# A change to a kernel

A Trainium2 kernel in raw Bass. Each change is traced through the code before it is run; then its result is given, and at the end why.

## The inputs

From the reference program:

~~~python
D_MODEL = 2048
BATCH = 1
SEQ = 256
DEPTH = 1
HEAD_DIM = 128
N_SB_HEADS = 8
N_NSA_HEADS = 8
N_NSA_KV = 2
NSA_GROUP = N_NSA_HEADS // N_NSA_KV
SB_WIDTH = N_SB_HEADS * HEAD_DIM
NSA_WIDTH = N_NSA_HEADS * HEAD_DIM
KV_WIDTH = N_NSA_KV * HEAD_DIM
MIX_WIDTH = SB_WIDTH + NSA_WIDTH
N_GATES = 3 * N_NSA_HEADS
IN_SPLITS = (SB_WIDTH, SB_WIDTH, SB_WIDTH, NSA_WIDTH, KV_WIDTH, KV_WIDTH, KV_WIDTH, KV_WIDTH, KV_WIDTH, KV_WIDTH, N_GATES)
IN_COLS = sum(IN_SPLITS)
Q_BLOCK = 128
CMP_BLOCK = 32
CMP_STRIDE = 16
CMP_HIDDEN = 256
SEL_BLOCK = 64
N_SELECT = 16
SEL_Q_CHUNK = 32
WINDOW = 512
N_BUCKETS = 32
MAX_DISTANCE = 128
PEER_HEADS = 8
PEER_N_KEYS = 128
PEER_N_EXPERTS = PEER_N_KEYS * PEER_N_KEYS
PEER_D_KEY = 256
PEER_TOPK = 16
PEER_TOKEN_CHUNK = 128
EPS = 1e-6
NEG = -1e30
BIG = 1e30
kernel_name = 'hybrid_sb_nsa_peer_layer'
_drawn_inputs = setup_inputs
def setup_inputs(seed: int = 0) -> dict:
    key = jax.random.key(seed)
    ks = jax.random.split(key, 19)
    f32 = jnp.float32
    L = DEPTH
    def nrm(k, shape, scale):
        return jax.random.normal(k, shape, f32) * scale
    def gain(k, shape):
        return 1.0 + 0.02 * jax.random.normal(k, shape, f32)
    return {
        'x': nrm(ks[0], (BATCH, SEQ, D_MODEL), 1.0),
        'norm1_g': gain(ks[1], (L, D_MODEL)),
        'w_in': nrm(ks[2], (L, D_MODEL, IN_COLS), D_MODEL ** -0.5),
        'cmp_pe': nrm(ks[3], (L, CMP_BLOCK, HEAD_DIM), 0.2),
        'cmp_k_w1': nrm(ks[4], (L, CMP_BLOCK * HEAD_DIM, CMP_HIDDEN), (CMP_BLOCK * HEAD_DIM) ** -0.5),
        'cmp_k_w2': nrm(ks[5], (L, CMP_HIDDEN, HEAD_DIM), CMP_HIDDEN ** -0.5),
        'cmp_v_w1': nrm(ks[6], (L, CMP_BLOCK * HEAD_DIM, CMP_HIDDEN), (CMP_BLOCK * HEAD_DIM) ** -0.5),
        'cmp_v_w2': nrm(ks[7], (L, CMP_HIDDEN, HEAD_DIM), CMP_HIDDEN ** -0.5),
        'q_norm_g': gain(ks[8], (L, HEAD_DIM)),
        'k_norm_g': gain(ks[9], (L, HEAD_DIM)),
        'rel_bias_table': nrm(ks[10], (N_BUCKETS, N_NSA_HEADS), 0.5),
        'sb_out_g': gain(ks[11], (L, SB_WIDTH)),
        'nsa_out_g': gain(ks[12], (L, NSA_WIDTH)),
        'w_out': nrm(ks[13], (L, MIX_WIDTH, D_MODEL), MIX_WIDTH ** -0.5),
        'norm2_g': gain(ks[14], (L, D_MODEL)),
        'peer_w_query': nrm(ks[15], (L, D_MODEL, PEER_HEADS * PEER_D_KEY), D_MODEL ** -0.5),
        'peer_sub_keys': nrm(ks[16], (L, PEER_HEADS, 2, PEER_N_KEYS, PEER_D_KEY // 2), (PEER_D_KEY // 2) ** -0.5),
        'peer_expert_u': nrm(ks[17], (L, PEER_N_EXPERTS, D_MODEL), D_MODEL ** -0.5),
        'peer_expert_v': nrm(ks[18], (L, PEER_N_EXPERTS, D_MODEL), 0.5),
    }
def setup_inputs(seed=0):
    import zlib
    import numpy as np
    out = dict(_drawn_inputs(seed))
    spreads = {}
    factors = {'q_norm_g': 3.388,
     'k_norm_g': 3.317,
     'sb_out_g': 28.928,
     'nsa_out_g': 29.453,
     'norm2_g': 16.037}
    for name, (base, spread) in spreads.items():
        noise = np.random.default_rng([zlib.crc32(name.encode()), seed]).standard_normal(out[name].shape)
        drawn = base * np.exp(spread * noise) if base else spread * noise
        out[name] = jnp.asarray(drawn.astype(out[name].dtype))
    for name, factor in factors.items():
        out[name] = (out[name] * factor).astype(out[name].dtype)
    return out
~~~

## The kernel

This version passes the check below. Parts that the changes do not touch are left out, as marked.

~~~python
from contextlib import ExitStack
import numpy as np
import concourse.bass as bass
from concourse import mybir
ALU = mybir.AluOpType
ACT = mybir.ActivationFunctionType
F32 = mybir.dt.float32
F32R = mybir.dt.float32r
U32 = mybir.dt.uint32
AX_X = mybir.AxisListType.X
P = 128
T = 256
D = 2048
TT = T // P
KC = D // P
# ... lines 16 to 26 left out
NKEYS = 128
TOPK = 16
HP = 2 * NH
NE = NKEYS * NKEYS
# ... lines 31 to 35 left out
RAW = 4
SPLIT = 2
STEP = 1024
CHUNK = 512
W_IN_CHUNKS = COL_GATE // CHUNK
STEPS_PER_CHUNK = D * CHUNK // P // STEP
TAIL_STEPS = 2
TAIL_K = KC // TAIL_STEPS
W_CHUNKS = D // CHUNK
# ... lines 45 to 71 left out
BIG = 128 * T
# ... lines 73 to 78 left out
HEADS = TT * NH
# ... lines 80 to 93 left out
LAST_STEPS = 1
PICKS = HEADS * TOPK
def place_of(n):
    return n // NH, n % NH
def parts_at(n, k):
    if n == 0:
        return [p for p in (2 * (k - 4), 2 * (k - 4) + 1) if 0 <= p < 10]
    return [k] if k < 10 else []
# ... lines 102 to 114 stand in the diff
GROUPS = P // GROUP_TOKENS
TURN_0, GROUP_0, GROUP_EVERY, TURN_1 = 133, 140, 3, 246
DENSE_PLACES, DENSE_EARLY = 4, 1
SEAM_HOT = 3
SEAM = sorted([(i, "dve", i) for i in range(GROUPS) if i % 3] + [(i + 2, "pe", i) for i in range(GROUPS) if i % 2])
SEAM_V = {(e, i): V_BESIDE + n for n, (_, e, i) in enumerate(SEAM)}
# ... lines 121 to 126 stand in the diff
    return (m - EARLY_ROWS) % RING if m < U_WIDE else NARROW[(m - U_WIDE) % len(NARROW)]
def before_in_place(m):
    return max((f for f in range(m) if u_place(f) == u_place(m)), default=-1)
def uses_of_place(m):
    return sum(u_place(f) == u_place(m) for f in range(m + 1))
def v_place(k):
    return k % V_FIRST_PLACES if k < V_BESIDE else (k - V_BESIDE) % V_PLACES
def v_before(k):
# ... lines 135 to 137 left out
def v_until(m):
    return max(0, m - V_FROM + 1) // 4
def v_at(m):
    return range(v_until(m - 1), v_until(m))
def group_at(m):
    i, rest = divmod(m - GROUP_0, GROUP_EVERY)
    return i if rest == 0 and 0 <= i < GROUPS else None
def v_on_pe(k):
    return k < V_BESIDE or (k < V_AFTER and SEAM[k - V_BESIDE][1] == "pe")
def pe_adds(k):
    return sum(v_on_pe(f) for f in range(k))
def dve_adds(k):
    return k - pe_adds(k)
def used_count(n):
    return USED_ORDER.index(n) + 1 if n < QUERY_CYCLED else n + 1
# ... lines 153 to 159 left out
def layer(nc, x, norm1_g, w_in, cmp_pe, cmp_k_w1, cmp_k_w2, cmp_v_w1, cmp_v_w2, q_norm_g, k_norm_g,
          rel_bias_table, sb_out_g, nsa_out_g, w_out, norm2_g, peer_w_query, peer_sub_keys,
          peer_expert_u, peer_expert_v, onehot, out):
    with ExitStack() as ctx:
        at_sbuf = {}
        def sb(name, shape, dt=F32):
            at_sbuf[name] = (nc.sbuf_base + 31) // 32 * 32
            return ctx.enter_context(nc.sbuf_tensor(name, shape, dt))
        sems = {}
        def sem(name):
            if name not in sems:
                sems[name] = ctx.enter_context(nc.semaphore(name))
            return sems[name]
        bias_dram = nc.dram_tensor("bias_dram", [NH, SHIFTS, BIAS_W + 1], F32, kind="Internal").ap()
        big = sb("big", [P, BIG])
# ... lines 175 to 177 left out
        assert at_sbuf["split_lo"] == at_sbuf["split_hi"] + 4 * SPLIT * STEP
        spare = nc.alloc_sbuf_tensor_at("spare", [P, RAW, STEP], F32, offset=at_sbuf["split_hi"])
        ht = sb("ht", [P, KC, 2 * T], F32R)
        more_rows = nc.alloc_sbuf_tensor_at("more_rows", [P, OLD_HT, D], F32, offset=at_sbuf["ht"])
# ... lines 182 to 184 left out
        pick_row = sb("pick_row", [P, PICKS], U32)
        pick_exp = sb("pick_exp", [P, PICKS])
        pick_dot = sb("pick_dot", [P, PICKS])
        pick_keys = sb("pick_keys", [P, 2, PICKS])
        picks_t = sb("picks_t", [P, 3, P])
        pick_act = sb("pick_act", [P, PICKS])
        pick_w = sb("pick_w", [P, PICKS])
# ... lines 192 to 195 left out
        psf = ps[:, :, :].rearrange("p b n -> p (b n)")
        at = [0]
        def tiny(n):
            at[0] += n
            assert at[0] <= 320
# ... lines 201 to 220 left out
        at_big = [0]
        def part(n, at=None):
            a = at_big[0] if at is None else at
            at_big[0] = a + n
            assert a + n <= BIG
            return big[:, a:a + n]
        X = part(TT * D).rearrange("p (t d) -> p t d", t=TT)
        A_PROJ = TT * D
        PROJ = part(TT * IN_COLS).rearrange("p (t n) -> p t n", t=TT)
        MIX = part(TT * D).rearrange("p (t d) -> p t d", t=TT)
        A_XN = A_PROJ + TT * IN_COLS + TT * D
        XN = part(TT * D).rearrange("p (t d) -> p t d", t=TT)
# ... lines 233 to 240 left out
        A_QT = at_big[0]
# ... lines 242 to 245 left out
        neg_tri, neg_ones, before = part(P), part(P), part(P)
        cmp_p = KVC.rearrange("p b g n -> p (b g n)")[:, 0:16 * NC]
        SQ = big[:, A_QT:A_QT + 2048]
        SQK = big[:, A_QT + 2048:A_QT + 3072]
        gain_rows = MIX[:, 0, 1536:1536 + P]
        HG = big[:, A_XN:A_XN + CMP_HIDDEN]
        HGT = big[:, A_XN + 512:A_XN + 768].rearrange("p (f n) -> p f n", f=2)
        KCV = big[:, A_XN + 768:A_XN + 1280].rearrange("p (v g n) -> p v g n", v=2, g=NG)
        KCT = big[:, A_XN + 1280:A_XN + 1312].rearrange("p (g n) -> p g n", g=NG)
        KSQ = big[:, A_XN + 1312:A_XN + 1568].rearrange("p (g n) -> p g n", g=NG)
        GATES_T = big[0:N_GATES, A_XN + 1312:A_XN + 1568]
# ... lines 257 to 263 left out
        PQT = part(HP * T, A_PROJ).rearrange("p (w n) -> p w n", w=HP)
# ... lines 265 to 267 left out
        gain_row2 = part(D)
        ring = [part(D) for _ in range(2)]
        ring_rest = part(STEP)
        assert at_big[0] <= A_XN
        ring += [more_rows[:, i, :] for i in range(OLD_HT)]
        ring += [key_rows, gain_row2]
        head_s = part(2 * NKEYS, A_XN + TT * D).rearrange("p (s n) -> p s n", s=2)
# ... lines 275 to 281 left out
        head_ab = part(2 * TOPK).bitcast(U32).rearrange("p (s k) -> p s k", s=2)
        head_abf = part(2 * TOPK).rearrange("p (s k) -> p s k", s=2)
        A_X1T = BIG - KC * T - RAW * STEP
        assert at_big[0] <= A_X1T
        x1t = part(KC * T, A_X1T).rearrange("p (k n) -> p k n", k=KC)
        ahead = part(RAW * STEP).rearrange("p (s n) -> p s n", s=RAW)
        assert at_sbuf["raw"] == at_sbuf["big"] + 4 * BIG and at_sbuf["split_hi"] == at_sbuf["raw"] + 4 * RAW * STEP
        dense0 = nc.alloc_sbuf_tensor_at("dense0", [P, NKEYS, P], F32, offset=at_sbuf["big"] + 4 * A_X1T)
        dense1 = part(NKEYS * P, A_PROJ).rearrange("p (a t) -> p a t", a=NKEYS)
# ... lines 291 to 296 stand in the diff
        assert at_big[0] <= A_X1T
        v_rows = nc.alloc_sbuf_tensor_at("v_rows", [P, OLD_HT * D], F32, offset=at_sbuf["ht"])
        head_eq = sb("head_eq", [P, 2, TOPK, TOPK])
        x_rows = x.rearrange("b (t p) d -> p (b t) d", p=P)
        out_rows = out.rearrange("b (t p) d -> p (b t) d", p=P)
        win_k = w_in[0].rearrange("(k p) n -> p k n", p=P)
        wout_k = w_out[0].rearrange("(k p) n -> p k n", p=P)
        wq_k = peer_w_query[0].rearrange("(k p) n -> p k n", p=P)
        u_table, v_table = peer_expert_u[0], peer_expert_v[0]
        raw_loaded = [sem(f"raw_loaded{i}") for i in range(RAW)]
        cmp_loaded = {n: sem(f"cmp_loaded_{n}") for n in CMP_PLACES if n[:3] != "raw"}
        hi_done, split_done, split_free = sem("hi_done"), sem("split_done"), sem("split_free")
        acc_free = sem("acc_free")
        cmp_used = sem("cmp_used")
        out_stored = sem("out_stored")
        gathered = [sem(f"gathered{i}") for i in range(RING)]
        v_gathered = [sem(f"v_gathered{i}") for i in range(V_PLACES)]
        dense_loaded = [sem(f"dense_loaded{i}") for i in range(DENSE_PLACES)]
        head_step, dotted, added, pe_added = sem("head_step"), sem("dotted"), sem("added"), sem("pe_added")
        token_made, group_moved, dense_used = sem("token_made"), sem("group_moved"), sem("dense_used")
# ... lines 317 to 322 stand in the diff
            if n < QUERY_CYCLED:
                return "ring" + str(n - QUERY_FIRST)
            i = (n - QUERY_CYCLED) % QUERY_CYCLE
            return ("raw", "spare", "ahead")[i // RAW] + str((0, 2, 1, 3)[i % RAW] if i // RAW == 1 else i % RAW)
        def query_place(n):
            k, i = query_name(n)[:-1], int(query_name(n)[-1])
            if k == "pqt":
                return PQT[:, 4 * i:4 * i + 4, :].rearrange("p w n -> p (w n)")
            if k == "rest":
# ... lines 332 to 340 left out
        def v_row(k):
            o = OLD_HT * D - (v_place(k) + 1) * V_ROW
            return v_rows[:, o:o + V_ROW]
# ... lines 344 to 362 left out
        def score_at(head, s):
            o = head % 2 * 2 * NKEYS + s * NKEYS
            return ps[:, 6 + head % 4 // 2, o:o + NKEYS]
# ... lines 366 to 369 left out
        def _(sp):
# ... lines 371 to 375 left out
            def chunk(src_k, c, signal, first):
                for s in range(STEPS_PER_CHUNK):
                    if first is not None or s >= RAW:
                        sp.wait_ge(signal, (0 if first is None else first) + s - (RAW if first is None else 0) + 1)
                    load(s % RAW, src_k[:, 2 * s:2 * s + 2, bass.ds(c * CHUNK, CHUNK)], (2, CHUNK))
            def load_x(q):
                v = slice(q * CHUNK, (q + 1) * CHUNK)
                sp.dma_start(X[:, :, v], x_rows[:, :, v]).then_inc(sem(f"x_loaded{q}"), 16)
            def load_w(s):
                load(s, win_k[:, 2 * s:2 * s + 2, 0:CHUNK], (2, CHUNK))
# ... lines 386 to 393 left out
            for src, row, n in ((norm2_g[0], G_NORM2, 16), (sb_out_g[0], G_MIX, 8),
                                (nsa_out_g[0], G_MIX + 8, 8), (q_norm_g[0], G_Q, 1), (k_norm_g[0], G_K, 1)):
                sp.dma_start(gain_rows[row:row + n, :], src.rearrange("(a n) -> a n", n=P)).then_inc(sem("gains_loaded"), 16)
# ... lines 397 to 399 left out
            for s in range(RAW, STEPS_PER_CHUNK):
                sp.wait_ge(split_done, SP_IN + s - RAW + 1)
                load(s % RAW, win_k[:, 2 * s:2 * s + 2, 0:CHUNK], (2, CHUNK))
            sp.dma_start(W_TAIL, win_k[:, :, COL_GATE:IN_COLS]).then_inc(sem("tail_loaded"), 16)
            for v, w2 in enumerate((cmp_k_w2, cmp_v_w2)):
# ... lines 405 to 407 left out
            def load_query(n):
                c, q = divmod(n, STEPS_PER_CHUNK)
                if c:
                    src, a = wq_k[:, 2 * q:2 * q + 2, c * CHUNK:(c + 1) * CHUNK], 2
# ... lines 412 to 437 left out
            for s in range(9, CMP_STEPS):
                sp.wait_ge(cmp_used, CMP_PLACES.index(CMP_PLACES[s]) // 2 * 2 + 2)
                load_cmp(s)
            for p, (c, n) in enumerate(OUT_ORDER):
# ... lines 442 to 448 left out
                if p == 9:
                    sp.wait_ge(sem("nsa_out"), 1)
                    sp.dma_start(SK, peer_sub_keys[0].rearrange("h s n d -> n (h s) d")).then_inc(sem("keys_loaded"), 16)
                    sp.dma_start(gain_row2, norm2_g.broadcast_to([P, D])).then_inc(sem("gain_row_loaded"), 16)
# ... lines 453 to 464 left out
            sp.wait_ge(dotted, PICKS)
            for a in range(NKEYS):
                if a == DENSE_EARLY:
                    sp.wait_ge(token_made, TT * P)
                if a >= DENSE_PLACES:
                    sp.wait_ge(dense_used, a - DENSE_PLACES + 1)
                sp.dma_start(dense_rows[:, a % DENSE_PLACES, :], dense_src[:, a, V_ROW:D]).then_inc(dense_loaded[a % DENSE_PLACES], 16)
            for h in range(2):
                v = slice(h * V_ROW // 2, (h + 1) * V_ROW // 2)
                sp.wait_ge(sem("half_added"), h + 1)
                sp.dma_start(out_rows[:, 1, v], X[:, 1, v]).then_inc(out_stored, 16)
            for t in range(TT):
                v = slice(V_ROW + t * CHUNK, D)
                sp.wait_ge(sem("dense_out"), t + 1)
                sp.dma_start(out_rows[:, t, v], X[:, t, v]).then_inc(out_stored, 16)
            sp.wait_ge(out_stored, 16 * 6)
        @block.gpsimd
        def _(pool):
# ... lines 483 to 520 left out
            def v_gather(k):
                f = v_before(k)
                if f < 0:
                    pool.wait_ge(dotted, U_WIDE if v_place(k) < V_FIRST_PLACES else PICKS - len(NARROW) + 4)
                elif v_on_pe(f):
                    pool.wait_ge(pe_added, pe_adds(f) + 1)
                else:
                    pool.wait_ge(added, dve_adds(f) + 1)
# ... lines 529 to 554 left out
        def _(act):
# ... lines 556 to 563 left out
            def hi_steps(uses0, n0, a, b):
                for s in range(a, b):
                    loaded_at(s % RAW, uses0 + (s // RAW + 1))
                    act.wait_ge(split_free, n0 + s + 1)
                    act.activation(split_hi[:, s % SPLIT, :], raw[:, s % RAW, :], ACT.Copy).then_inc(hi_done, 1)
# ... lines 569 to 577 left out
            def scale_rows(n, src, a=0, b=D, r=1):
                act.wait_ge(sem("inverse_rms"), n)
                act.activation(XN[:, 1, a:b], src[:, 1, a:b], ACT.Copy, scale=rstd[:, r:r + 1]).then_inc(sem("rows_normed"), 1)
# ... lines 581 to 587 left out
            act.activation(split_hi[:, 0, 0:CHUNK], raw[:, 0, 0:CHUNK], ACT.Copy).then_inc(sem("first_hi"), 1)
            act.activation(split_hi[:, 0, CHUNK:STEP], raw[:, 0, CHUNK:STEP], ACT.Copy).then_inc(hi_done, 1)
# ... lines 590 to 596 left out
            for h in range(2):
                hi_steps(RAW_IN // RAW, SP_IN, 5 + h, 6 + h)
                v = slice(h * (D // 2), (h + 1) * (D // 2))
                act.activation(XN[:, 1, v], X[:, 1, v], ACT.Square, accum_out=x_sums[:, 1, h:h + 1]).then_inc(sem("x_squares"), 1)
            hi_steps(RAW_IN // RAW, SP_IN, 7, STEPS_PER_CHUNK)
            act.wait_ge(sem("gains_turned"), 1)
            act.activation(gain_cols[:, KC:G_ALL], ps[:, 6, KC:G_ALL], ACT.Copy).then_inc(sem("gains_ready"), 1)
# ... lines 604 to 606 left out
            for n in range(BESIDE_STEPS):
                g = FIRST_BESIDE * STEPS_PER_CHUNK + n
                if n >= SPLIT:
                    loaded(act, g % RAW, RAW_IN + g)
                    act.wait_ge(split_free, SP_IN + g + 1)
                    act.activation(split_hi[:, g % SPLIT, :], raw[:, g % RAW, :], ACT.Copy).then_inc(hi_done, 1)
                b = n // 12
                if n % 12 == 1:
                    act.wait_ge(sem("sb_products"), SB_PRODUCTS * b + SB_TURNED)
                    act.activation(QKT[:, :, 0:T], ps[:, 4:8, 0:T], ACT.Copy, scale=SCALE).then_inc(sem("sb_acts"), 1)
# ... lines 617 to 629 left out
            for s in range(TAIL_STEPS):
                act.wait_ge(split_free, SP_TAIL + s + 1)
                act.activation(split_hi[:, s, 0:TAIL_K * N_GATES], tail_raw[:, s * TAIL_K * N_GATES:(s + 1) * TAIL_K * N_GATES], ACT.Copy).then_inc(hi_done, 1)
            act.wait_ge(split_free, SP_OUT + 2)
            act.activation(GATES_T, ps[0:N_GATES, 2, 0:T], ACT.Copy).then_inc(sem("gates_ready"), 1)
# ... lines 635 to 658 left out
            def round_turned(r):
# ... lines 660 to 662 left out
                act.activation(T2r[:, r % 4, :], ps[:, 2 + r % 2, 0:3 * P], ACT.Copy).then_inc(sem("ns_pt"), 1)
            def slc_out(r):
                act.wait_ge(sem("ns_pv"), r + 1)
                act.wait_ge(sem("ns_coef"), r // 2 + 1)
                for t in range(TT):
                    act.activation(MIX[:, t, 1024 + r * HD:1024 + (r + 1) * HD], ps[:, 4, t * P:(t + 1) * P],
                                   ACT.Copy, scale=round_coef[:, r, t:t + 1]).then_inc(sem("slc_out"), 1)
# ... lines 670 to 676 left out
            act.activation(HGT.rearrange("p f n -> p (f n)"), ps[:, 7, CMP_HIDDEN:2 * CMP_HIDDEN], ACT.Copy).then_inc(sem("cmp_acts"), 1)
            round_exp(0)
            for i in range(ROUNDS + 1):
# ... lines 680 to 688 left out
                if i in (6, 8, 10, 12):
                    j = (i - 6) // 2
                    act.wait_ge(sem("cmp_products"), CMP_P_TURNED + 2 * j)
                    act.activation(PCT[0:NC, 4 * j:4 * j + 4, :].rearrange("p b n -> p (b n)"), ps[0:NC, 7, :], ACT.Copy).then_inc(sem("cmp_acts"), 1)
# ... lines 693 to 697 left out
            scale_rows(6, MIX, D // 2, D, 3)
# ... lines 699 to 702 left out
            def x1_columns(c):
                act.wait_ge(sem("x1_turned1"), c + 1)
                for k in range(4 * c, 4 * c + 4):
                    o = 5 * 512 + k % 4 * P
                    ins = act.activation(x1t[:, k, P:T], psf[:, o:o + P], ACT.Copy, scale=gain_cols[:, G_NORM2 + k:G_NORM2 + k + 1])
                ins.then_inc(sem("x1t_ready1"), 1)
            for p in range(8, len(OUT_ORDER)):
                if p >= 12:
                    hi_out(p)
                if p in (14, 16):
# ... lines 713 to 715 left out
                    act.activation(SKT[:, half * NH:(half + 1) * NH, :].rearrange("p w n -> p (w n)"), psf[:, b * 512:(b + 2) * 512],
                                   ACT.Copy).then_inc(sem("keys_ready"), 1)
            def query_out(c):
                act.wait_ge(query_used, (c + 1) * STEPS_PER_CHUNK)
                act.activation(PQT[:, 4 * c:4 * c + 4, :].rearrange("p w n -> p (w n)"), psf[:, 4 * 512:6 * 512], ACT.Copy).then_inc(sem("pq_ready"), 1)
# ... lines 721 to 730 left out
            def pick_diag(m):
                if m % TOPK == 0 or m >= V_BESIDE:
# ... lines 733 to 736 left out
                act.activation(diag[:, j % DIAGS, :], ident[:, :], ACT.Copy, scale=pick_w[:, m:m + 1]).then_inc(sem("diag_made"), 1)
            for h in range(2):
                act.wait_ge(sem("first_queries"), h + 1)
                act.activation(PQT[:, 2 * h:2 * h + 2, 0:P], ps[:, 2 * h, 0:2 * P].rearrange("p (w n) -> p w n", w=2), ACT.Copy).then_inc(sem("pq_first"), 1)
# ... lines 741 to 743 left out
            act.activation(PQT[:, 0:4, P:T], ps[:, 1, :].rearrange("p (w n) -> p w n", w=4), ACT.Copy).then_inc(sem("pq_first"), 1)
            act.wait_ge(sem("inverse_rms"), 7)
            head_exp(0)
            def picks_here(o, n, scale=1.0):
                act.activation(picks_t[:, o:o + n, :].rearrange("p s n -> p (s n)"), psf[:, TURN_BANK * 512 + o * P:TURN_BANK * 512 + (o + n) * P],
                               ACT.Copy, scale=scale).then_inc(sem("picks_here"), 1)
            def hot_first(i):
# ... lines 751 to 759 left out
                for j in range(GROUP_TOKENS):
                    token = i * GROUP_TOKENS + j
                    v = hot0[:, 0, j, :]
                    act.activation(v, v, ACT.Copy, scale=picks_t[:, 2, token:token + 1]).then_inc(sem("hot_act"), 1)
            def hot_weights(i):
                act.wait_ge(sem("hot_pair"), 2 * i + 1)
                for j in range(GROUP_TOKENS):
                    v = hot1[:, i % SEAM_HOT, 0, j, :]
                    token = i * GROUP_TOKENS + j
                    act.activation(v, v, ACT.Copy, scale=picks_t[:, 2, token:token + 1]).then_inc(sem("hot_act"), 1)
            def group_out(t, i):
                act.wait_ge(token_made, t * P + (i + 1) * GROUP_TOKENS)
                act.activation(dense_w[t][:, :, i * GROUP_TOKENS:(i + 1) * GROUP_TOKENS],
                               ps[:, 3 + i % 2, :].rearrange("p (j a) -> p a j", j=GROUP_TOKENS), ACT.Copy).then_inc(group_moved, 1)
            for m in range(PICKS):
# ... lines 775 to 783 left out
                if m == TURN_0 + 1:
                    act.wait_ge(sem("picks_turned"), 1)
                    picks_here(0, 1, 1.0 / NKEYS)
# ... lines 787 to 789 left out
                if i is not None:
# ... lines 791 to 793 left out
                if m == TURN_1 + 1:
                    group_out(0, GROUPS - 1)
                    act.wait_ge(sem("picks_turned"), 2)
                    picks_here(0, 1, 1.0 / NKEYS)
                    picks_here(1, 1)
                for p in v_at(m):
                    pick_diag(p)
            head_gelu(HEADS - 1)
            act.wait_ge(sem("picks_turned"), 3)
            picks_here(2, 1)
            act.wait_ge(sem("picks_here"), 5)
            for i in range(GROUPS):
                hot_weights(i)
                if i:
                    group_out(1, i - 1)
# ... lines 809 to 817 stand in the diff
            act.wait_ge(sem("dense_copied"), 1)
            act.dma_start(out_rows[:, 1, v], X[:, 1, v]).then_inc(out_stored, 16)
        @block.vector
        def _(dve):
            dve_step = sem("dve_step")
            steps = [0]
            def link(ins):
                steps[0] += 1
                ins.then_inc(dve_step, 1)
# ... lines 827 to 829 left out
            def lo(slot, n, width=STEP):
                dve.wait_ge(hi_done, n + 1)
                dve.tensor_tensor(split_lo[:, slot % SPLIT, 0:width], raw[:, slot, 0:width],
                                  split_hi[:, slot % SPLIT, 0:width].bitcast(F32), ALU.subtract).then_inc(split_done, 1)
# ... lines 834 to 838 left out
            def squares(src, dst, dump=None):
                if dump is None:
                    dump = XN[:, 0, 0:src.shape[1]]
                return dve.tensor_tensor_reduce(dump, src, src, 1.0, 0.0, ALU.mult, ALU.add, dst)
            def scale_rows(src, a=0, b=D, r=0):
                dve.tensor_scalar(XN[:, 0, a:b], src[:, 0, a:b], rstd[:, r:r + 1], None, ALU.mult).then_inc(sem("rows_normed"), 1)
            def turned_lo(use, gain0, k0=0, k1=KC):
                for k in range(k0, k1):
# ... lines 847 to 849 left out
                    dve.scalar_tensor_tensor(out=ht[:, k, T:2 * T], in0=psf[:, o:o + T],
                                             scalar=gain_cols[:, gain0 + k:gain0 + k + 1],
                                             in1=ht[:, k, 0:T].bitcast(F32), op0=ALU.mult,
                                             op1=ALU.subtract).then_inc(sem("ht_lo"), 1)
            def bank_pair(parity, width):
                return ps[:, 2 * parity:2 * parity + 2, 0:width]
            def to_proj(c, parity, n_end):
                dve.wait_ge(split_free, n_end + 2)
                for t in range(TT):
                    ins = dve.tensor_scalar(PROJ[:, t, bass.ds(c * CHUNK, CHUNK)], ps[:, 2 * parity + t, 0:CHUNK], x_rstd[:, t:t + 1],
# ... lines 860 to 863 left out
            for j, signal, made in ((0, sem("first_hi"), sem("first_lo")), (1, hi_done, split_done)):
                v = slice(j * CHUNK, (j + 1) * CHUNK)
                dve.wait_ge(signal, 1)
                dve.tensor_tensor(split_lo[:, 0, v], raw[:, 0, v], split_hi[:, 0, v].bitcast(F32), ALU.subtract).then_inc(made, 1)
# ... lines 868 to 885 left out
            def k_squares():
                for b, col in enumerate((COL_KSLC, COL_KWIN)):
# ... lines 888 to 890 left out
            def nsa_sums(a, b):
                link(dve.tensor_reduce(nssq[:, a:b], big[:, A_QT + a * HD:A_QT + b * HD].rearrange("p (h d) -> p h d", d=HD), AX_X, ALU.add))
# ... lines 893 to 899 left out
            def k_norm():
                dve.wait_ge(sem("inverse_rms"), norms[0])
                for b, col in enumerate((COL_KSLC, COL_KWIN)):
# ... lines 903 to 907 left out
            def blocks():
                pe = gain_cols[:, G_PE:G_ALL].unsqueeze(2).broadcast_to([P, CMP_BLOCK, NC])
                dve.wait_ge(sem("blocks_cleared"), 2)
                for v in range(2):
                    for g in range(NG):
                        src = KVC[:, v, g, :]
                        windows = bass.AP(tensor=src.tensor, offset=src.offset, ap=[list(src.ap[0]), [1, CMP_BLOCK], [CMP_STRIDE, NC]])
# ... lines 915 to 950 left out
            dve.tensor_scalar(x_rstd, ssq[:, 0:TT], 1.0 / D, EPS, ALU.mult, ALU.add).then_inc(sem("mean_square"), 1)
# ... lines 952 to 992 left out
            dve.tensor_copy(KVC.rearrange("p b g n -> p (b g n)"), psf[:, 6 * 512:8 * 512]).then_inc(sem("kvc_ready"), 1)
            for s in range(TAIL_STEPS):
                dve.wait_ge(hi_done, SP_TAIL + s + 1)
                w = TAIL_K * N_GATES
                dve.tensor_tensor(split_lo[:, s, 0:w], tail_raw[:, s * w:(s + 1) * w],
                                  split_hi[:, s, 0:w].bitcast(F32), ALU.subtract).then_inc(split_done, 1)
# ... lines 999 to 1010 left out
            dve.tensor_scalar(rstd[:, 0:TT], ssq[:, 0:TT], 2.0 / D, EPS, ALU.mult, ALU.add).then_inc(sem("mean_square"), 1)
# ... lines 1012 to 1018 left out
            dve.tensor_scalar(KT.rearrange("p b g n -> p (b g n)"), psf[:, 2 * 512:4 * 512], gain_cols[:, G_K:G_K + 1], -SCALE, ALU.mult, ALU.mult).then_inc(sem("k_ready"), 1)
# ... lines 1020 to 1047 left out
            def cmp_step(i):
# ... lines 1049 to 1061 left out
                if i == 3:
# ... lines 1063 to 1070 left out
                    dve.tensor_tensor(cpr, cpr, row_max.unsqueeze(2).broadcast_to([P, 16, NC]), ALU.subtract).then_inc(sem("cmp_vectors"), 1)
# ... lines 1072 to 1104 left out
            dve.tensor_scalar(rstd[:, TT:2 * TT], ssq[:, TT:2 * TT], 2.0 / D, EPS, ALU.mult, ALU.add).then_inc(sem("mean_square"), 1)
# ... lines 1106 to 1111 left out
            def to_x1(c):
                dve.wait_ge(split_free, SP_OUT + OUT_ORDER.index((c, STEPS_PER_CHUNK - 1)) + 1 + 2)
# ... lines 1114 to 1119 left out
            def x1_mean_square(t):
                link(dve.tensor_reduce(ssq[:, t:t + 1], x1_ssq[:, t * W_CHUNKS:(t + 1) * W_CHUNKS], AX_X, ALU.add))
                norms[0] += 1
                dve.tensor_scalar(rstd[:, t:t + 1], ssq[:, t:t + 1], 1.0 / D, EPS, ALU.mult, ALU.add).then_inc(sem("mean_square"), 1)
            def x1_gained(c, t):
                v = slice(c * CHUNK, (c + 1) * CHUNK)
                dve.tensor_tensor(XN[:, t, v], X[:, t, v], gain_row2[:, v], ALU.mult).then_inc(sem("rows_gained"), 1)
# ... lines 1127 to 1241 left out
            def first_keys(v, scores):
# ... lines 1243 to 1248 left out
                step(dve.tensor_scalar(head_topf[:, 0, v], head_topi[:, 0, v], float(NKEYS), None, ALU.mult))
# ... lines 1250 to 1258 left out
            def pick_dot_of(m):
                row = row_here(dve, m)
                dve.tensor_tensor_reduce(row, row, XN[:, place_of(m // TOPK)[0], :], 1.0, 0.0, ALU.mult, ALU.add,
# ... lines 1262 to 1286 left out
            def v_add(k):
                t = place_of(k // TOPK)[0]
                row = v_here(dve, k)
                if dve_adds(k):
                    dve.wait_ge(added, dve_adds(k))
                if k == PICKS - 1:
                    for h in range(2):
                        v = slice(h * V_ROW // 2, (h + 1) * V_ROW // 2)
                        dve.scalar_tensor_tensor(out=X[:, t, v], in0=row[:, v], scalar=pick_w[:, k:k + 1], in1=X[:, t, v],
                                                 op0=ALU.mult, op1=ALU.add).then_inc(sem("half_added"), 1)
                    return
                v = X[:, t, 0:V_ROW]
                dve.scalar_tensor_tensor(out=v, in0=row, scalar=pick_w[:, k:k + 1], in1=v, op0=ALU.mult, op1=ALU.add).then_inc(added, 1)
            def tile_out(n):
                dve.wait_ge(pe_added, pe_adds(PICKS))
                dve.wait_ge(added, n)
                v = X[:, 0, 0:V_ROW]
                dve.tensor_tensor(v, v, psf[:, 0:V_ROW], ALU.add).then_inc(sem("out_ready"), 1)
                dve.wait_ge(sem("out_ready"), 1)
# ... lines 1306 to 1313 left out
            assert first_step[0] == FIRST_READ
# ... lines 1315 to 1324 left out
            dve.tensor_tensor(pick_exp[:, 0:TOPK], head_best, head_best[:, 0:1].broadcast_to([P, TOPK]), ALU.subtract).then_inc(sem("first_exp"), 1)
# ... lines 1326 to 1332 left out
            for m in range(PICKS):
# ... lines 1334 to 1341 left out
                if i is not None:
                    if i == 0:
                        dve.wait_ge(sem("picks_here"), 2)
                    hot_a(i)
            dve.wait_ge(dotted, PICKS)
            dve.wait_ge(sem("picks_here"), 4)
            hot_pair(0)
            weigh(HEADS - 1)
            dve.wait_ge(sem("head_weighted"), HEADS)
            for i in range(1, GROUPS):
# ... lines 1352 to 1358 stand in the diff
            dve.wait_ge(dense_used, NKEYS)
            for t in range(TT):
                v = X[:, t, V_ROW + t * CHUNK:D]
                o = DENSE_AT[t] + t * CHUNK
                dve.tensor_tensor(v, v, psf[:, o:DENSE_AT[t] + V_DENSE], ALU.add).then_inc(sem("dense_out"), 1)
        @block.tensor
        def _(pe):
            def turn_rows(use, normed, k0=0, k1=KC):
                pe.wait_ge(sem("rows_normed"), normed)
                for k in range(k0, k1):
                    for t in range(TT):
                        o = turned_at(use, k) + t * P
                        ins = pe.transpose(psf[:, o:o + P], XN[:, t, k * P:(k + 1) * P], ident[:, :])
                    if k % 2:
                        ins.then_inc(sem("rows_turned"), 1)
            def gemm_step(acc, slot, ks, width, n, halves=False):
                if not halves:
                    pe.wait_ge(split_done, n + 1)
                for j, k in enumerate(ks):
# ... lines 1378 to 1381 left out
                    for t in range(TT):
                        h_h = ht[:, k, t * P:(t + 1) * P]
                        h_l = ht[:, k, T + t * P:T + (t + 1) * P]
# ... lines 1385 to 1390 left out
            def gemm_chunk(ch, parity, n0, use):
                pe.wait_ge(acc_free, ch + 1)
                acc = [ps[:, 2 * parity + t, :] for t in range(TT)]
                for s in range(STEPS_PER_CHUNK):
                    if parity == 0:
                        rows_turned_lo(use, s)
                    gemm_step(acc, s % SPLIT, (2 * s, 2 * s + 1), CHUNK, n0 + s)
# ... lines 1398 to 1401 left out
            def sb_turn(b):
                for h in range(4):
                    for s, col in enumerate((COL_QSB, COL_KSB)):
                        ins = turn_head(4 + h, s * T, col + (4 * b + h) * HD)
                ins.then_inc(sem("sb_products"), 1)
            def sb_scores(b):
                pe.wait_ge(sem("sb_acts"), SB_ACTS * b + SB_Q)
                pe.wait_ge(sem("sb_vectors"), SB_VECTORS * b + SB_K)
                for h in range(4):
                    pe.matmul(ps[:, 4 + h, 0:T], QKT[:, h, T:T + P], QKT[:, h, 0:T], start=True, stop=False, skip_group_check=True)
                    ins = pe.matmul(ps[:, 4 + h, T:T + P], QKT[:, h, T + P:2 * T], QKT[:, h, P:T], start=False, stop=False, skip_group_check=True)
                ins.then_inc(sem("sb_products"), 1)
            def sb_cumsum(b):
                pe.wait_ge(sem("sb_vectors"), SB_VECTORS * b + SB_SOFTPLUS)
                for h in range(4):
                    pe.matmul(ps[:, 4 + h, 0:T], neg_tri[:, :], T2[:, h, 0:T], start=False, stop=False, skip_group_check=True)
                    pe.matmul(ps[:, 4 + h, P:T], neg_ones[:, :], T2[:, h, T:T + P], start=False, stop=False, skip_group_check=True)
                    ins = pe.matmul(ps[:, 4 + h, T:T + P], neg_tri[:, :], T2[:, h, T:T + P], start=False, stop=True, skip_group_check=True)
# ... lines 1420 to 1429 left out
            def compress(a, b):
                if a == 0:
                    pe.wait_ge(sem("blocks_ready"), 2 * NG)
                for s in range(a, b):
# ... lines 1434 to 1438 left out
                    for j in range(CMP_L):
                        l = CMP_L * s + j
                        o = j % 2 * CMP_HIDDEN
                        for v in range(2):
                            ins = pe.matmul(ps[64 * v:64 * v + 64, 7, 0:CMP_HIDDEN], BLK[:, v, l, :],
                                            here[v][:, j // 2, o:o + CMP_HIDDEN],
                                            start=l == 0, stop=l == CMP_BLOCK - 1, skip_group_check=True)
# ... lines 1446 to 1458 left out
            pe.transpose(psf[:, 0:KC], gain_rows[G_NORM1:G_NORM1 + KC, :], ident[0:KC, 0:KC]).then_inc(sem("gain1_turned"), 1)
            def turn_x(q):
                pe.wait_ge(sem(f"x_loaded{q}"), 16)
                for k in range(4 * q, 4 * q + 4):
                    for t in range(TT):
                        o = turned_at(0, k) + t * P
                        ins = pe.transpose(psf[:, o:o + P], X[:, t, k * P:(k + 1) * P], ident[:, :])
# ... lines 1466 to 1643 left out
            def turn_keys(half):
                b = 4 if half else 2
                for w in range(NH):
                    ins = pe.transpose(psf[:, b * 512 + w * P:b * 512 + (w + 1) * P], SK[:, half * NH + w, :], ident[:, :])
                ins.then_inc(sem("keys_turned"), 1)
            def turn_x1(c, t):
# ... lines 1650 to 1655 left out
                for k in range(4 * c, 4 * c + 4):
                    o = (4 + t) * 512 + k % 4 * P
                    ins = pe.transpose(psf[:, o:o + P], X[:, t, k * P:(k + 1) * P], ident[:, :])
                ins.then_inc(sem(f"x1_turned{t}"), 1)
            def out_tile(p, t, js=range(2)):
                c, n = OUT_ORDER[p]
                pe.wait_ge(split_done, SP_OUT + p + 1)
                for j in js:
                    k = 2 * n + j
                    w_h = split_hi[:, p % SPLIT, j * CHUNK:(j + 1) * CHUNK]
                    w_l = split_lo[:, p % SPLIT, j * CHUNK:(j + 1) * CHUNK]
                    h_h = ht[:, k, t * P:(t + 1) * P]
                    h_l = ht[:, k, T + t * P:T + (t + 1) * P]
# ... lines 1669 to 1690 left out
            def first_queries(h, t, bank, k0=0, k1=KC):
                for k in range(k0, k1):
# ... lines 1693 to 1697 left out
                    for w in range(2):
                        o = k % HEAD_K * 2 * HD + w * HD
                        a = (2 * h * t + w) * P
                        ins = pe.matmul(ps[:, bank, a:a + P], query_place(n)[:, o:o + HD], x1t[:, k, t * P:(t + 1) * P],
                                        start=k == 0 and w == 0 and not (t and h), stop=k == KC - 1, skip_group_check=True)
# ... lines 1703 to 1705 left out
            def queries(c, n):
# ... lines 1707 to 1710 left out
                for j in range(2):
                    k = 2 * n + j
                    for w in range(4):
                        o = j * CHUNK + w * HD
                        acc = ps[:, 4 + w // 2, w % 2 * T:(w % 2 + 1) * T]
                        ins = pe.matmul(acc, query_place(m)[:, o:o + HD], x1t[:, k, :], start=k == 0 and w % 2 == 0, stop=k == KC - 1, skip_group_check=True)
# ... lines 1717 to 1732 left out
            def pick_add(k):
                row = v_here(pe, k)
# ... lines 1735 to 1738 left out
                for c in range(0, V_ROW, CHUNK):
                    w = min(CHUNK, V_ROW - c)
                    ins = pe.matmul(psf[:, c:c + w], diag[:, j % DIAGS, :], row[:, c:c + w], start=k == 0, stop=j == pe_adds(PICKS) - 1)
                ins.then_inc(pe_added, 1)
            def turn_picks(t, parts):
                for o in parts:
                    v = slice(t * TILE_PICKS, (t + 1) * TILE_PICKS)
# ... lines 1746 to 1748 left out
            def group(t, i):
                if t * GROUPS + i >= 2:
                    pe.wait_ge(group_moved, t * GROUPS + i - 1)
                if t:
                    pe.wait_ge(sem("hot_pair"), 2 * (i + 1))
                else:
                    pe.wait_ge(sem("hot_act"), 2 * (i + 1) * GROUP_TOKENS)
                for j in range(GROUP_TOKENS):
                    if t:
                        pe.wait_ge(sem("hot_act"), 2 * P + i * GROUP_TOKENS + j + 1)
# ... lines 1759 to 1764 stand in the diff
                    for c in range(0, V_DENSE, CHUNK):
                        o, w = DENSE_AT[t] + c, min(CHUNK, V_DENSE - c)
                        ins = pe.matmul(psf[:, o:o + w], dense_w[t][:, a, :], row[:, c:c + w], start=a == 0, stop=a == NKEYS - 1,
                                        skip_group_check=True)
                ins.then_inc(dense_used, 1)
            def add_x1():
                pe.matmul(ps[:, 6, :], ident[:, :], X[:, 1, V_ROW:V_ROW + CHUNK], start=False, stop=False, skip_group_check=True)
            out_tile(len(OUT_ORDER) - 1, 0).then_inc(sem("last_out"), 1)
# ... lines 1773 to 1792 left out
            for m in range(PICKS):
# ... lines 1794 to 1804 left out
                if i is not None:
# ... lines 1806 to 1813 left out
            for i in range(GROUPS):
# ... lines 1815 to 1817 left out
            pe.wait_ge(group_moved, TT * GROUPS)
            for a in range(NKEYS):
# ... lines 1820 to 1825 left out
def kernel(**inputs):
# ... lines 1827 to 1839 left out
    args.append(nc.dram_tensor("out_0", (1, T, D), _mybir.dt.float32, kind="ExternalOutput").ap())
# ... lines 1841 to 1843 left out
~~~

## The check

Each version is built for the chip and then run in the instruction-level simulator with its race detector on. The run must end, and the outputs must be finite and agree with the reference within bounds. A version can fail by a data race, a semaphore race, a deadlock, NaN or inf, wrong values, a read of memory that it has not written, or a refusal by the build. The simulator fills memory that was never written with NaN and refuses most reads of bytes that still belong to an earlier tile. The race detector takes semaphore waits and drains, with what follows from them, as order. Queue order serves between TensorE's matmuls and transposes, except in the row-tile case below; on another engine it does not order a compute instruction's write after an earlier compute instruction's read, whatever the distance. It also counts as data races, when nothing orders them, two engines on one PSUM bank and 32-partition quadrant, reads included; two matmuls from different row tiles of one tiling mode into one bank and quadrant; and two Pool instructions in which different Q7 cores both read or both write the same 16 partitions, the cores being counted from each operand's start partition. A wait on an engine's compute instruction covers its earlier compute instructions. Most reads of SBUF or PSUM bytes last written under another tensor's name are refused, padding included.

## Change 1, to the kernel above

~~~diff
--- before.py
+++ after.py
@@ -102,13 +102,13 @@
 RING = 8
 EARLY, EARLY_ROWS = 6, 12
 OLD_HT = 4
-U_WIDE = 108
+U_WIDE = 90
 NARROW = (2, 3, 0, 1, 6, 7)
 WEIGHED = 2
-V_ROW = 1152
+V_ROW = 1024
 V_DENSE = D - V_ROW
-V_FROM, V_BESIDE = 112, 36
-V_FIRST_PLACES, V_PLACES = 3, 7
+V_FROM, V_BESIDE = 96, 40
+V_FIRST_PLACES, V_PLACES = 4, 5
 DIAGS = 4
 TILE_PICKS = NH * TOPK
 GROUP_TOKENS = 4
@@ -121,6 +121,12 @@
 V_AFTER = V_BESIDE + len(SEAM)
 TURN_BANK = 5
 DENSE_AT = (4 * 512, 6 * 512)
+HI_PLACES, HI_BEHIND = 3, 4
+SPLIT_BLOCKS = [a for a in range(HI_BEHIND, NKEYS) if a % 5 in (1, 2, 4)]
+SPLIT_AHEAD = 2
+OUT_0_AT = 62
+def split_after(n):
+    return [a for a in SPLIT_BLOCKS if max(0, a - SPLIT_AHEAD) * (PICKS - V_AFTER) // NKEYS == n]
 def u_place(m):
     if m < EARLY_ROWS:
         return RING - EARLY + m % EARLY
@@ -291,6 +297,11 @@
         dense_w = (dense0, dense1)
         dense_rows = part(DENSE_PLACES * V_DENSE).rearrange("p (s n) -> p s n", s=DENSE_PLACES)
         assert A_XN <= at_big[0] - DENSE_PLACES * V_DENSE and at_big[0] <= A_X1T
+        at_rows = at_big[0] - DENSE_PLACES * V_DENSE
+        dense_lo = nc.alloc_sbuf_tensor_at("dense_lo", [P, DENSE_PLACES, V_DENSE], F32R, offset=at_sbuf["big"] + 4 * at_rows)
+        dense_hi = nc.alloc_sbuf_tensor_at("dense_hi", [P, HI_PLACES, V_DENSE], F32R, offset=at_sbuf["ht"])
+        assert HI_PLACES * V_DENSE + V_PLACES * V_ROW <= OLD_HT * D
+        both_w = nc.alloc_sbuf_tensor_at("both_w", [P, TT, A_X1T - A_PROJ], F32R, offset=at_sbuf["big"] + 4 * A_PROJ)
         hot0 = ring_rest.rearrange("p (s j n) -> p s j n", s=2, j=GROUP_TOKENS)
         hot_at = at_big[0] - (DENSE_PLACES - DENSE_EARLY) * V_DENSE
         hot1 = part(SEAM_HOT * 2 * GROUP_TOKENS * P, hot_at).rearrange("p (i s j n) -> p i s j n", i=SEAM_HOT, s=2, j=GROUP_TOKENS)
@@ -317,6 +328,9 @@
         query_loaded = {n: sem(f"query_loaded_{n}") for n in
                         [k + str(i) for k in ("ahead", "raw", "spare", "ring") for i in range(RAW)] + ["pqt1", "pqt2", "pqt3", "rest0"]}
         query_used = sem("query_used")
+        dense_high, dense_split = sem("dense_high"), sem("dense_split")
+        def w_at(w, a):
+            return w[:, :, a * P:(a + 1) * P]
         def query_name(n):
             if n < QUERY_FIRST:
                 return ("ahead0", "ahead1", "ahead2", "ahead3", "pqt1", "pqt2", "pqt3", "rest0")[n]
@@ -809,9 +823,16 @@
                 if ("pe", i) in SEAM_V:
                     pick_diag(SEAM_V["pe", i])
             group_out(1, GROUPS - 1)
-            act.wait_ge(sem("out_ready"), 1)
-            act.wait_ge(added, dve_adds(TILE_PICKS))
-            act.dma_start(out_rows[:, 0, 0:V_ROW], X[:, 0, 0:V_ROW]).then_inc(out_stored, 16)
+            act.wait_ge(group_moved, TT * GROUPS)
+            for r, a in enumerate(SPLIT_BLOCKS):
+                act.wait_ge(dense_loaded[a % DENSE_PLACES], 16 * (a // DENSE_PLACES + 1))
+                act.wait_ge(dense_used, a - HI_BEHIND + 1)
+                act.activation(dense_hi[:, r % HI_PLACES, :], dense_rows[:, a % DENSE_PLACES, :], ACT.Copy).then_inc(dense_high, 1)
+                act.activation(w_at(both_w, a - HI_BEHIND), w_at(both_w, a).bitcast(F32), ACT.Copy).then_inc(dense_high, 1)
+                if a == OUT_0_AT:
+                    act.wait_ge(sem("out_ready"), 1)
+                    act.wait_ge(added, dve_adds(TILE_PICKS))
+                    act.dma_start(out_rows[:, 0, 0:V_ROW], X[:, 0, 0:V_ROW]).then_inc(out_stored, 16)
             act.wait_ge(dense_used, NKEYS)
             v = slice(V_ROW, V_ROW + CHUNK)
             act.activation(X[:, 1, v], ps[:, 6, :], ACT.Copy).then_inc(sem("dense_copied"), 1)
@@ -1352,7 +1373,16 @@
                 hot_pair(i)
                 if ("dve", i) in SEAM_V:
                     v_add(SEAM_V["dve", i])
+            def split_low(a):
+                r = SPLIT_BLOCKS.index(a)
+                dve.wait_ge(dense_high, 2 * r + 1)
+                dve.tensor_tensor(dense_lo[:, a % DENSE_PLACES, :], dense_rows[:, a % DENSE_PLACES, :],
+                                  dense_hi[:, r % HI_PLACES, :].bitcast(F32), ALU.subtract).then_inc(dense_split, 1)
+                dve.wait_ge(dense_high, 2 * r + 2)
+                dve.tensor_tensor(w_at(both_w, a), w_at(both_w, a).bitcast(F32), w_at(both_w, a - HI_BEHIND).bitcast(F32), ALU.subtract).then_inc(dense_split, 1)
             for k in range(V_AFTER, PICKS):
+                for a in split_after(k - V_AFTER):
+                    split_low(a)
                 if k == V_AFTER + V_PLACES:
                     tile_out(dve_adds(k))
                 v_add(k)
@@ -1759,6 +1789,19 @@
                     hot = hot1[:, i % SEAM_HOT, :, j, :] if t else hot0[:, :, j, :]
                     pe.matmul(ps[:, 3 + i % 2, j * P:(j + 1) * P], hot[:, 1, :], hot[:, 0, :], start=True, stop=True).then_inc(token_made, 1)
             def dense(a):
+                if a in SPLIT_BLOCKS:
+                    r = SPLIT_BLOCKS.index(a)
+                    pe.wait_ge(dense_split, 2 * r + 2)
+                    hi, low = dense_hi[:, r % HI_PLACES, :], dense_lo[:, a % DENSE_PLACES, :]
+                    for t in range(TT):
+                        w_hi, w_low = w_at(both_w, a - HI_BEHIND)[:, 1 - t, :], w_at(both_w, a)[:, 1 - t, :]
+                        for w, row in ((w_hi, hi), (w_hi, low), (w_low, hi)):
+                            for c in range(0, V_DENSE, CHUNK):
+                                o = DENSE_AT[t] + c
+                                last = a == NKEYS - 1 and w is w_low
+                                ins = pe.matmul(psf[:, o:o + CHUNK], w, row[:, c:c + CHUNK], start=False, stop=last, skip_group_check=True)
+                    ins.then_inc(dense_used, 1)
+                    return
                 pe.wait_ge(dense_loaded[a % DENSE_PLACES], 16 * (a // DENSE_PLACES + 1))
                 row = dense_rows[:, a % DENSE_PLACES, :]
                 for t in range(TT):
~~~

### Trace

1. The hunks in order.
- Constants: `U_WIDE` 90, `V_ROW` 1024 (so `V_DENSE` = 1024), `V_FROM, V_BESIDE` 96, 40, `V_FIRST_PLACES, V_PLACES` 4, 5.
- New `HI_PLACES` 3, `HI_BEHIND` 4, `SPLIT_BLOCKS`, `SPLIT_AHEAD`, `OUT_0_AT` 62, `split_after`.
- Three float32r aliases: `dense_lo` over `dense_rows` in `big`, `dense_hi` over `ht`, `both_w` over `dense1` and `dense0`.
- Semaphores `dense_high`, `dense_split`; helper `w_at`.
- ScalarE: two copies per split block; the store of tile 0 moves under `a == OUT_0_AT`.
- VectorE: `split_low` between the `v_add` calls.
- TensorE: `dense(a)` gets a three-product float32r branch into banks 4 to 7.

2. Counts. `GROUPS` = 32. `SEAM` has 21 "dve" and 16 "pe" entries, 37 in all, so `V_AFTER` = 77 and `PICKS - V_AFTER` = 179. `v_until(255)` = 160 // 4 = 40 = `V_BESIDE`; the old values gave 144 // 4 = 36, so the relation holds. `SPLIT_BLOCKS` = 4, 6, 7, 9, 11, 12, 14, …, 126, 127. 62 % 5 = 2, so the store is issued and `out_stored` still reaches 96. `split_after` places a = 4 at n = 2, a = 62 at n = 83, a = 127 at n = 174, all below 179: every block is split once.

3. Geometry. `A_X1T` = 32768 − 4096 − 4096 = 24576, `A_PROJ` = 4096. `both_w` rows are 20480 long: index 0 starts at `dense1`, index 1 at 24576, which is `dense0`. The `1 - t` index therefore picks `dense_w[t]`. Index 1 runs to float 45056 of `big`, beyond `dense0`'s end at 40960, but `w_at` reaches only column 16384. `dense_rows` follows `dense1` at 20480 and ends at 24576, meeting both asserts exactly. 3·1024 + 5·1024 = 8192 meets the `ht` assert exactly. `hot_at` = 21504, and `hot1` takes 3072 floats up to 24576. No new space is allocated.

4. Does `dense_hi` collide with `v_rows`? `dense_hi` covers floats 0 to 3072 of `ht`. `v_row` place 4 starts at 8192 − 5·1024 = 3072, so the two touch without overlap. Older gathers into `more_rows[0]` and `[1]` were read by dots; VectorE waits `dotted >= PICKS` before `hot_pair(0)`, which precedes tile 1's tokens and `group_moved` = 64, which ScalarE now waits for. That chain orders the old reads before the copy.

5. Early V places against the ring. Four first places cover floats 4096 to 8192, which is `more_rows[2]`, `[3]`, ring 4 and 5; `NARROW` omits exactly those. Place 4 lies in ring 3 and waits `dotted >= PICKS - 6 + 4` = 254. With `U_WIDE` = 90, (m − 90) % 6 = 1 gives last m = 253, met at count 254. The wait is tight but sufficient. First gathers wait `dotted >= 90`, covering all wide uses.

6. Slots of `dense_hi`. Trip r overwrites slot r % 3, last read by block `SPLIT_BLOCKS[r-3]`. From a = 9 on (9 after 4, 11 after 6, 12 after 7) that block is a − 5. `act.wait_ge(dense_used, a - HI_BEHIND + 1)` means block a − 4 is complete, and with it a − 5 in TensorE order. VectorE's read of that slot preceded `dense_split`, which TensorE waited for. The slot is free.

7. Weight slot a − 4. The same wait covers TensorE's read of block a − 4's own weights or its low part. That slot is never a high slot of another block, since only block a maps to it. VectorE's write of the low part there (when a − 4 is split) precedes `dense_split` and so `dense_used`. VectorE's overwrite of `w_at(both_w, a)` waits `dense_high >= 2r+2`, after ScalarE's read.

8. `dense_lo` in place. `dense_high >= 2r+1` orders the write after ScalarE's read of the row and, through ScalarE's `dense_loaded` wait, after the DMA. The next load into the place waits `dense_used >= a + 1`. Each new semaphore has one incrementing engine in queue order, so the counts are unambiguous.

9. Deadlock. `tile_out` runs at n = 5, before block 62's split at n = 83, so `out_ready` is met. `dve_adds(128)` = 128 − 56 = 72 is reached once k = 127 (n = 50) is added, also earlier. `tile_out` waits `pe_added >= 56`; splits for a = 4 (n = 2) and a = 6 (n = 5, issued before `tile_out`) need `dense_used` 1 and 3, which TensorE gives after the groups, and the last `pick_diag` is before ScalarE's new loop. Gathers for `v_add` wait only on earlier adds and, at place 4's first use, on `dotted` (step 5). The place of `add_x1` in TensorE's loop is left out. No cycle appears.

10. PSUM. Tile 0 takes banks 4 and 5, tile 1 banks 6 and 7, each chunk 512 columns, one bank. Block 0 is unsplit and carries `start=True`; split blocks use `start=False`; block 127 sets `stop` on its last product. `pick_add` now needs only banks 0 and 1. The `Sum` w_hi·hi + w_hi·low + w_low·hi drops only low·low.

11. Who writes the bytes that ScalarE first reads as `both_w`? The read is `w_at(both_w, a).bitcast(F32)` at a = 4: floats 4608 to 4736 of `big` for index 0, and `dense0[:, 4, :]` for index 1. The writer is `group_out`: `act.activation(dense_w[t][:, :, i * GROUP_TOKENS:...], ...)`, where `dense0` is its own tensor from `alloc_sbuf_tensor_at("dense0", ...)` and `dense1` is a view of `big`. No hunk changes `dense_w = (dense0, dense1)`, and no printed line writes block 4 under `both_w`; the only `both_w` writes go to a − 4 (block 0) and, later, to block a by VectorE. `bitcast` alters the dtype of the pattern, not its tensor. The check refuses most reads of bytes last written under another tensor's name, and this read, ScalarE's second instruction at r = 0, is then refused on every schedule. It is well ordered by `group_moved` = 64, so no race precedes it.

12. The other names. `dense_rows` is loaded and read under `big`. `dense_hi` is written before it is read. `dense_lo` is written under its name before TensorE reads it, and the next DMA rewrites under `big`. Those are consistent. The in-place instruction reads `big` and writes `dense_lo` element for element at one address, which comes after step 11 in any case.

13. Legality. ScalarE copies into float32r and VectorE subtracts into float32r, with `.bitcast(F32)` on float32r inputs; all operands are SBUF, start at partition 0, and are 4-byte aligned. The matmuls have float32r on both sides, 128 by 128 stationary and 512 moving columns. Whether the allocator accepts `both_w`, an 80 KiB-per-row alias spanning `big`, `raw` and the split buffers, the Trainium skill does not say; its end, 4·45056 bytes past `big`, lies inside allocated space.

14. Weighing. Waits, slots and banks close in steps 4 to 10. The one fault that is certain is the first read of `both_w` block 4, whose bytes were last written as `big` and `dense0`. A build refusal of the aliases would come earlier but nothing printed shows one. The forecast is a refused read of another tensor's bytes at ScalarE's first weight copy.

Verdict before the run: it reads memory that it has not written, or goes out of bounds (chance of passing: 30 in 100).

### Result

The version read memory that it had not written, or went out of bounds.

~~~text
RuntimeError: Attempt to read data for sbuf tensor both_w_54 (id: 29) accessed memory that's potentially conflicting with
  - big (line 173, 
~~~

## Trying a fix

Step 11 found it: the message names `both_w_54` reading bytes of `big` (line 173), then is cut. ScalarE's and VectorE's reads of unsplit weights must use `dense_w[t]`, the name `group_out` wrote, one tile each; `both_w` should hold only the float32r parts.

~~~diff
--- before.py
+++ after.py
@@ -829,5 +829,7 @@
                 act.wait_ge(dense_used, a - HI_BEHIND + 1)
                 act.activation(dense_hi[:, r % HI_PLACES, :], dense_rows[:, a % DENSE_PLACES, :], ACT.Copy).then_inc(dense_high, 1)
-                act.activation(w_at(both_w, a - HI_BEHIND), w_at(both_w, a).bitcast(F32), ACT.Copy).then_inc(dense_high, 1)
+                for t in range(TT):
+                    ins = act.activation(w_at(both_w, a - HI_BEHIND)[:, 1 - t, :], dense_w[t][:, a, :], ACT.Copy)
+                ins.then_inc(dense_high, 1)
                 if a == OUT_0_AT:
                     act.wait_ge(sem("out_ready"), 1)
@@ -1380,5 +1382,8 @@
                                   dense_hi[:, r % HI_PLACES, :].bitcast(F32), ALU.subtract).then_inc(dense_split, 1)
                 dve.wait_ge(dense_high, 2 * r + 2)
-                dve.tensor_tensor(w_at(both_w, a), w_at(both_w, a).bitcast(F32), w_at(both_w, a - HI_BEHIND).bitcast(F32), ALU.subtract).then_inc(dense_split, 1)
+                for t in range(TT):
+                    ins = dve.tensor_tensor(w_at(both_w, a)[:, 1 - t, :], dense_w[t][:, a, :],
+                                            w_at(both_w, a - HI_BEHIND)[:, 1 - t, :].bitcast(F32), ALU.subtract)
+                ins.then_inc(dense_split, 1)
             for k in range(V_AFTER, PICKS):
                 for a in split_after(k - V_AFTER):
~~~

Block a is read as `dense_w[t]` before any `both_w` write reaches its bytes, since VectorE's low part of block a waits for `dense_high` 2r + 2 and block a + 4's high part waits for `dense_used` a + 1. Each pair of instructions signals once, on its last, so both counts stay two per block. The remaining risks are the in-place VectorE write under another name and a second fault in left-out lines or in float32r accuracy. The waits traced close, so a pass is likelier than not. Chance of passing: 76 in 100.

The patched version was refused by the build.

~~~text
DOES NOT COMPILE: (TensorTensor: I-6923)Source Kernel "kernel:"File "kernel.py",line 1385 [INTERNAL_ERROR] [NCC_IBIR228] State buffer allocation failed: total size of tensors that need to be allocated in state buffer to execute I-6923 exceeds state buffer per-partition capacity.
Total accessed bytes per partition: 229384
Tensor details:
dense0_51: 65536 Bytes per Partition and total of: 8388608 Bytes in SB
both_w_54: 163840 Bytes per Partition and total of: 20971520 Bytes in SB
both_w_54: 163840 Bytes per Partition and total of: 20971520 Bytes in SB
SB partition size: 229376
[cut]
~~~

### A second try, on top of the first

The first try's cause is not refuted: the simulator was never reached. Its patch fell short because it named two large tensors in one instruction. The build adds whole tensors: `dense0_51` 65536 bytes plus `both_w_54` 163840 is already 229376, and the total of 229384 exceeds the partition's 229376. Tile 1 would be worse, since `dense1` belongs to `big`: 4 · 32768 = 131072, plus 163840, is 294912. ScalarE's copies pair the same tensors. The size comes from `both_w` spanning `TT` rows of `A_X1T - A_PROJ` = 20480 floats, although 16384 are used in each. A repair must keep the reads through `dense_w[t]` and give each tile its own float32r alias of `NKEYS * P` floats, at the same addresses, for every user of `both_w`.

~~~diff
--- before.py
+++ after.py
@@ -302,5 +302,6 @@
         dense_hi = nc.alloc_sbuf_tensor_at("dense_hi", [P, HI_PLACES, V_DENSE], F32R, offset=at_sbuf["ht"])
         assert HI_PLACES * V_DENSE + V_PLACES * V_ROW <= OLD_HT * D
-        both_w = nc.alloc_sbuf_tensor_at("both_w", [P, TT, A_X1T - A_PROJ], F32R, offset=at_sbuf["big"] + 4 * A_PROJ)
+        both_w = [nc.alloc_sbuf_tensor_at(f"both_w{t}", [P, NKEYS * P], F32R, offset=at_sbuf["big"] + 4 * o)
+                  for t, o in enumerate((A_X1T, A_PROJ))]
         hot0 = ring_rest.rearrange("p (s j n) -> p s j n", s=2, j=GROUP_TOKENS)
         hot_at = at_big[0] - (DENSE_PLACES - DENSE_EARLY) * V_DENSE
@@ -331,5 +332,5 @@
         dense_high, dense_split = sem("dense_high"), sem("dense_split")
         def w_at(w, a):
-            return w[:, :, a * P:(a + 1) * P]
+            return w[:, a * P:(a + 1) * P]
         def query_name(n):
             if n < QUERY_FIRST:
@@ -830,5 +831,5 @@
                 act.activation(dense_hi[:, r % HI_PLACES, :], dense_rows[:, a % DENSE_PLACES, :], ACT.Copy).then_inc(dense_high, 1)
                 for t in range(TT):
-                    ins = act.activation(w_at(both_w, a - HI_BEHIND)[:, 1 - t, :], dense_w[t][:, a, :], ACT.Copy)
+                    ins = act.activation(w_at(both_w[t], a - HI_BEHIND), dense_w[t][:, a, :], ACT.Copy)
                 ins.then_inc(dense_high, 1)
                 if a == OUT_0_AT:
@@ -1383,6 +1384,6 @@
                 dve.wait_ge(dense_high, 2 * r + 2)
                 for t in range(TT):
-                    ins = dve.tensor_tensor(w_at(both_w, a)[:, 1 - t, :], dense_w[t][:, a, :],
-                                            w_at(both_w, a - HI_BEHIND)[:, 1 - t, :].bitcast(F32), ALU.subtract)
+                    ins = dve.tensor_tensor(w_at(both_w[t], a), dense_w[t][:, a, :],
+                                            w_at(both_w[t], a - HI_BEHIND).bitcast(F32), ALU.subtract)
                 ins.then_inc(dense_split, 1)
             for k in range(V_AFTER, PICKS):
@@ -1800,5 +1801,5 @@
                     hi, low = dense_hi[:, r % HI_PLACES, :], dense_lo[:, a % DENSE_PLACES, :]
                     for t in range(TT):
-                        w_hi, w_low = w_at(both_w, a - HI_BEHIND)[:, 1 - t, :], w_at(both_w, a)[:, 1 - t, :]
+                        w_hi, w_low = w_at(both_w[t], a - HI_BEHIND), w_at(both_w[t], a)
                         for w, row in ((w_hi, hi), (w_hi, low), (w_low, hi)):
                             for c in range(0, V_DENSE, CHUNK):
~~~

Each alias is now 65536 bytes. The largest sum is `big` with one alias, 131072 + 65536 = 196608; tile 0's pair makes 131072. Both stay below 229376. Addresses, waits and counts are unchanged, so the order traced before holds. What could still fail is the simulator's view of VectorE's in-place write under a second name, or something in left-out lines, since the patched version has not yet been simulated. Chance of passing: 80 in 100.

The patched version passed the check.

The run confirms that tile 0's and tile 1's instructions fit the build's limit and that the in-place subtract is accepted; the patched version was not run on a chip. The patch only quiets the check: addresses, values and waits stay as they were. It gives up the single instruction for both tiles, two per split block on ScalarE and on VectorE.

## Why change 1 failed

The rule is the check's: most reads of bytes last written under another tensor's name are refused, and this one was. Before the change `dense` read the weights as `dense_w[t][:, a, :]`, the name under which `group_out` writes them. Only the checker objects to the new name: `group_moved` orders the read after the writes, and the bytes read as F32 are the same either way; no chip run of either version is shown.

The second fault has its own rule, from the build's message: it counts each tensor that one instruction names at its full size, whatever slice is accessed, and aliases at shared addresses are counted separately. The failing version's weight instructions named `both_w` alone, so the limit was not met until the reads went back to `dense_w[t]`.

The trace in hindsight. Step 11 decided it, with the right bytes (4608 to 4736), writer and rule.

Step 12 is false in "comes after step 11 in any case": the `dense_lo` subtract waits only `dense_high >= 2r+1` = 1, raised by the row copy, so nothing orders it after the weight copy. The patched version keeps that line, so the check accepts it.

Step 3's "meeting both asserts exactly" holds only for the end, 24576 = `A_X1T`: the start, 20480, clears `A_XN` = 4096 + 2·5656 + 4096 = 19504 by 976 floats. Step 13's list of what `both_w` spans stops short: its end, float 45056, lies 4096 floats past the end of the split buffers at 40960, though `w_at` never reaches there. Neither slip changes the forecast.

The other counts recompute: 37, 77, 179, n = 2, 5, 83, 174, m = 253, 56 and 72.

Step 5 rested on the left-out body of `v_before`, step 9 on the left-out place of `add_x1`. On step 13's doubt the runs say two things: the build accepts the alias, 163840 bytes (160 KiB) per partition for its two rows, while an instruction's total stays within the limit, and refuses it beside `dense0`. The patched version, with the same wait values, supports steps 4 to 10 in the simulator.

To carry over. When a change lays a new tensor over existing SBUF bytes with `alloc_sbuf_tensor_at`, find the first read of each slice under the new name and check that its last writer used that name. A `bitcast` changes the dtype, not the tensor, so for most reads old contents must be read through the name that wrote them. Then add up the full sizes of the tensors that one instruction names, since the build counts overlapping aliases separately.
